# A change to a kernel

A Trainium2 kernel in raw Bass. Each change is traced through the code before it is run; then its result is given, and at the end why.

## The inputs

From the reference program:

~~~python
D_MODEL = 2048
BATCH = 1
SEQ = 256
DEPTH = 2
PLE_DIM = 256
N_BRANCH = 3
BRANCH_W = D_MODEL // 2
W_A = BRANCH_W
S5_GROUP = 16
S5_GROUPS = W_A // S5_GROUP
S5_STATE = 64
S5_DT_MIN = 0.001
S5_DT_MAX = 0.1
W_B = BRANCH_W
HY_ORDER = 2
HY_EMB = 33
HY_FF = 64
HY_DECAY_TARGET = 0.01
HY_FAST_DECAY = 0.3
HY_SLOW_DECAY = 1.5
MLA_HEADS = BRANCH_W // 128
MLA_NOPE = 128
MLA_ROPE = 64
MLA_V = 128
MLA_Q_LORA = D_MODEL // 4
MLA_KV_LORA = D_MODEL // 4
W_C = MLA_HEADS * MLA_V
ROPE_BASE = 10000.0
Q_BLOCK = 128
LN_EPS = 1e-5
RMS_EPS = 1e-6
DEEPNORM_ALPHA = (2 * DEPTH) ** 0.25
DEEPNORM_BETA = (8 * DEPTH) ** -0.25
SPLIT_SIZES = (W_A, W_A, 3 * W_B, W_B, MLA_Q_LORA, MLA_KV_LORA, MLA_ROPE, W_C,
               N_BRANCH * D_MODEL, D_MODEL)
N_IN = sum(SPLIT_SIZES)
kernel_name = "hybrid_s5_hyena_mla_deepnorm_encoder"
~~~

The reference program's inputs, by name, type and shape:

~~~text
x: float32 [1, 256, 2048]
p: float32 [2, 1, 256, 256]
positions: int32 [1, 256]
w_in: float32 [2, 2048, 16448]
s5_lambda_re: float32 [2, 2, 64, 64]
s5_lambda_im: float32 [2, 2, 64, 64]
s5_log_dt: float32 [2, 2, 64]
s5_b_re: float32 [2, 2, 64, 64, 16]
s5_b_im: float32 [2, 2, 64, 64, 16]
s5_c_re: float32 [2, 2, 64, 16, 64]
s5_c_im: float32 [2, 2, 64, 16, 64]
s5_d: float32 [2, 1024]
s5_w_glu: float32 [2, 1024, 1024]
s5_b_glu: float32 [2, 1024]
hy_conv_w: float32 [2, 3, 3072]
hy_conv_b: float32 [2, 3072]
hy_w1: float32 [2, 33, 64]
hy_b1: float32 [2, 64]
hy_w2: float32 [2, 64, 64]
hy_b2: float32 [2, 64]
hy_freq: float32 [2, 2, 64]
hy_w3: float32 [2, 64, 4096]
hy_b3: float32 [2, 4096]
hy_bias: float32 [2, 2, 1024]
mla_q_norm: float32 [2, 512]
mla_w_uq: float32 [2, 512, 1536]
mla_kv_norm: float32 [2, 512]
mla_w_ukv: float32 [2, 512, 2048]
w_lift: float32 [2, 3, 1024, 2048]
w_out: float32 [2, 2048, 2048]
w_ple: float32 [2, 256, 2048]
ln_g: float32 [2, 2048]
ln_b: float32 [2, 2048]
~~~

## The kernel

This version passes the check below. Parts that the changes do not touch are left out, as marked.

~~~python
import math
from contextlib import ExitStack
import numpy as np
import concourse.bass as bass
from concourse import mybir
F32 = mybir.dt.float32
F32R = mybir.dt.float32r
I32 = mybir.dt.int32
ALU = mybir.AluOpType
ACT = mybir.ActivationFunctionType
AX = mybir.AxisListType.X
P = 128
# ... lines 13 to 24 left out
CHUNKS = 4
CW = 512
# ... lines 27 to 42 left out
PI_2 = float(np.float32(np.float64(round((TWO_PI - PI_1) * 2 ** 21)) / 2 ** 21))
# ... lines 44 to 84 left out
    before = sum(FILLS[s][bank] for s in STAGES[:STAGES.index(stage)])
# ... lines 86 to 88 left out
def columns(*parts):
    at, out = 0, {}
    for name, n in parts:
        out[name] = (at, at + n)
        at += n
    return out, at
LP, LP_N = columns(("lam_re", COLS), ("lam_im", COLS), ("log_dt", COLS), ("d4", WT * PAIRS), ("b_glu", WT),
                   ("conv_w0", 24), ("conv_w1", 24), ("conv_w2", 24), ("conv_b", 24), ("hy_bias", 16),
# ... lines 97 to 103 stand in the diff
    def did(self, ins):
        ins.then_inc(self.sem, 1)
        self.n += 1
    def wait(self, back=0):
        self.eng.wait_ge(self.sem, self.base + (self.n - back))
# ... lines 109 to 113 left out
        base, n, per = self.outer
# ... lines 115 to 118 left out
def trunk(nc, x, blocks, lp, ln, bc, w1, w2, b3, decay, feats, pT, pos, angles, consts, out):
    with ExitStack() as ctx:
        def sb(name, cols, parts=P, dt=F32):
            return ctx.enter_context(nc.sbuf_tensor(name, [parts, cols], dt))
        def sem(name):
            return ctx.enter_context(nc.semaphore(name))
        XX = sb("XX", 2 * DT * T, dt=F32R)
        XH, XL = XX[:, 0:DT * T], XX[:, DT * T:2 * DT * T]
        ring = sb("ring", RING * HALF)
        WH, WL = sb("WH", BLK, dt=F32R), sb("WL", BLK, dt=F32R)
# ... lines 129 to 134 stand in the diff
        SM = sb("SM", 8)
        arena_at = nc.sbuf_base
        ARENA = nc.alloc_sbuf_tensor_at("ARENA", [P, 130 * T + T // 2], F32, offset=arena_at)
        def area(at, n):
            return ARENA[:, at * T:(at + n) * T]
        def parts(name, at, n):
            return nc.alloc_sbuf_tensor_at(name, [P, n * T], F32R, offset=arena_at + at * T * 4)[:]
# ... lines 142 to 145 left out
        def con(name):
            return CON[:, CP[name][0]:CP[name][1]]
# ... lines 148 to 154 left out
        dft_cos, dft_sin = con("cos").rearrange("p (k f) -> p k f", k=2), con("sin").rearrange("p (k f) -> p k f", k=2)
        idft_cos, idft_sin = con("icos"), con("isin")
        ident, ones, half_pi, token4 = con("ident"), con("ones"), ANG[:, 1:2], con("token4")
        PROJ = area(1, 64)
        PROJt = split(PROJ, 64)
        U = area(65, 8)
        Ut = split(U, WT)
        BC_AT = 49 * T
        U4 = area(73, 8)
        T1, T2, V = area(65, 4), area(69, 4), area(81, 4)
        SP = area(85, 5)[:, 0:16 * SEG]
        TH, R4, RR = (area(85, 5)[:, 16 * SEG + i * COLS:16 * SEG + (i + 1) * COLS] for i in range(3))
        E, ET, F, M = area(90, 8), area(98, 4), area(102, 10), area(112, 2)
        CS, RT = area(116, 4), area(120, 2)
        LE, GT = area(122, 2), area(124, 3)[:, 0:COLS * 10]
        BK = ARENA[:, 126 * T + T // 2:130 * T + T // 2]
        Y4 = area(0, 1)
        UP = [(ET if m < 4 else BK)[:, m % 4 * T:(m % 4 + 1) * T] for m in range(WT)]
        SP0 = area(25, 3)
        LRAW, GRAW = area(65, 3)[:, 0:640], area(68, 3)[:, 0:640]
        PA, PB = area(71, 1), area(72, 1)
        YAH, YAL, SIG = parts("YAH", 73, 8), parts("YAL", 81, 8), area(89, 8)
        SQ = area(121, 8)
        RS = area(113, 2)
        PR = area(71, 2)
        ROT = area(65, 4)
        ROOTS = [area(117 + i, 1) for i in range(4)]
        PT = area(89, 4)
        KT, VV = area(93, 4), area(97, 8)
# ... lines 184 to 190 stand in the diff
        SUM = area(117, 4)
        H1, W1, W2, FE, ARG = area(0, 1), area(69, 1)[:, 0:P], area(69, 1)[:, P:2 * P], area(70, 1), [area(41, 1), area(42, 1), area(67, 1)]
        H2 = area(129, 1)
        YCH, YCL, YBH, YBL = parts("YCH", 73, 8), parts("YCL", 51, 8), parts("YBH", 105, 8), parts("YBL", 113, 8)
        MIX, PLE = area(25, 16), area(65, 16)
        PLEt = split(PLE, DT)
        GA, LM = split(area(65, 2), 2), split(area(67, 2), 2)
        PTI = area(45, 2)
        MIXH, MIXL = parts("MIXH", 90, 16), parts("MIXL", 106, 16)
        RES = area(0, 16)
        RESt = split(RES, DT)
        XN = area(41, 16)
        STATS = area(122, 1)
        def tiles(buf, at, n, w=T):
            return buf[:, at:at + n * w].rearrange("p (n w) -> p n w", w=w)
        bank = [ctx.enter_context(nc.psum_tensor(f"bank{b}", [P, CW], F32)) for b in range(8)]
        w_loaded = [sem(f"w_loaded{s}") for s in range(RING)]
        w_used = [sem(f"w_used{s}") for s in range(RING)]
        wh_ready = [sem(f"wh_ready{q}") for q in range(4)]
        parts_used = [sem(f"parts_used{q}") for q in range(4)]
        xh_ready, xl_ready = sem("xh_ready"), sem("xl_ready")
        yh_ready, yl_ready = sem("yh_ready"), sem("yl_ready")
        psum_full = [sem(f"psum_full{b}") for b in range(8)]
        psum_free = [sem(f"psum_free{b}") for b in range(8)]
# ... lines 215 to 222 stand in the diff
        half_angles, tanh_ready = sem("half_angles"), sem("tanh_ready")
        us_written, us_landed, u4_loaded = sem("us_written"), sem("us_landed"), sem("u4_loaded")
        moved = sem("moved")
        e_ready, bk_ready = sem("e_ready"), sem("bk_ready")
        frac_ready, phase_ready = sem("frac_ready"), sem("phase_ready")
        f_ready, m_ready, s_ready = sem("f_ready"), sem("m_ready"), sem("s_ready")
        ys_written, y4_free, y_loaded = sem("ys_written"), sem("y4_free"), sem("y_loaded")
        gelu_ready, z_ready, glu_done = sem("gelu_ready"), sem("z_ready"), sem("glu_done")
        sq_ready, latent_ready, qk_ready = sem("sq_ready"), sem("latent_ready"), sem("qk_ready")
        max_ready, prob_ready = sem("max_ready"), sem("prob_ready")
        arg_ready, hid_ready = sem("arg_ready"), sem("hid_ready")
        taps_ready, abs_ready, ed_ready = sem("taps_ready"), sem("abs_ready"), sem("ed_ready")
        sums_ready = sem("sums_ready")
        z_in, yf_ready, yb_ready = sem("z_in"), sem("yf_ready"), sem("yb_ready")
        mix_ready, ples_ready = sem("mix_ready"), sem("ples_ready")
        root_ready = sem("root_ready")
        var_ready, res_ready = sem("var_ready"), sem("res_ready")
        stored = sem("stored")
# ... lines 241 to 243 left out
        def load_number(layer, block_, turn=0, per=0):
# ... lines 245 to 247 left out
        def split_number(layer, block_, turn=0, per=0):
# ... lines 249 to 262 left out
        def make_wh(act, half, layer, *which):
            act.wait_ge(w_loaded[slot(which[0], half)], load_number(layer, *which) * 16)
            for q in (2 * half, 2 * half + 1):
                act.wait_ge(parts_used[q], split_number(layer, *which))
                nc.scalar.activation(wh[q], raw(which[0], q), ACT.Copy).then_inc(wh_ready[q], 1)
        def make_wl_quarter(q, layer, *which):
            nc.vector.wait_ge(wh_ready[q], split_number(layer, *which))
            nc.vector.tensor_tensor(wl[q], raw(which[0], q), wh[q].bitcast(F32),
                                    ALU.subtract).then_inc(w_used[slot(which[0], q // 2)], 1)
        def make_wl(eng, vec, layer, *which, halves=(0, 1)):
            for half in halves:
                for q in (2 * half, 2 * half + 1):
                    eng.wait_ge(wh_ready[q], split_number(layer, *which))
                    vec.tensor_tensor(wl[q], raw(which[0], q), wh[q].bitcast(F32),
                                      ALU.subtract).then_inc(w_used[slot(which[0], half)], 1)
# ... lines 278 to 299 left out
        def _(pool):
# ... lines 301 to 306 left out
            pool.sem_inc(y4_free, 1)
            with pool.Fori(0, DEPTH) as layer:
# ... lines 309 to 311 left out
                pool.dma_start(area(49, 16), bc[layer]).then_inc(bc_loaded, 16)
                for m in range(WT):
# ... lines 314 to 316 left out
                    pool.sem_inc(us_landed, 1)
# ... lines 318 to 320 left out
                with pool.Fori(0, WT) as ct:
# ... lines 322 to 324 left out
                    pool.sem_inc(y4_free, 1)
                    by_pair = y_scratch[ct].rearrange("(t g) (q c) -> q g t c", t=STEP, q=PAIRS)
                    for q in range(PAIRS):
                        pool.dma_start(split(U4[32 * q:32 * q + 32, bass.ds(ct * T, T)], STEP), by_pair[q]).then_inc(y_loaded, 16)
                pool.wait_ge(yl_ready, layer * 4 + 1)
# ... lines 330 to 343 stand in the diff
                        pool.wait_ge(psum_free[7], read_out(layer, "hyc", 7, hyc(0, "inv", 1)))
                    pool.sem_inc(dec_free, 1)
                    pool.dma_start(DEC, decay[c]).then_inc(dec_loaded, 16)
                pool.wait_ge(yb_ready, layer * 8 + 8)
                pool.wait_ge(x_loaded[GROUPS - 1], 16)
# ... lines 349 to 364 left out
        def _(dve):
# ... lines 366 to 406 left out
            for i in range(GROUPS):
                dve.wait_ge(xh_ready, i + 1)
                v.tensor_tensor(group(XL, i), group(RES, i), group(XH, i).bitcast(F32), ALU.subtract).then_inc(xl_ready, 1)
# ... lines 410 to 414 left out
            with dve.Fori(0, DEPTH) as layer:
# ... lines 416 to 458 left out
                st.did(v.tensor_tensor(S[6], S[6], S[7], ALU.subtract)); st.wait()
# ... lines 460 to 471 left out
                st.did(v.tensor_tensor(lr[2], PA[:, 0:COLS], PB[:, 0:COLS], ALU.subtract)); st.wait()
# ... lines 473 to 476 left out
                def product(a, b, o, n, minus, plus):
# ... lines 478 to 481 left out
                    st.did(v.tensor_tensor(o_r, pa, pb, ALU.subtract)); st.wait()
# ... lines 483 to 515 left out
                with dve.Fori(0, WT) as ct:
# ... lines 517 to 540 left out
                    rows = [slice(64 * g, 64 * g + 64) for g in range(2)]
# ... lines 542 to 544 left out
                    for g in range(2):
                        v.tensor_tensor(own(E, 0, g), flat(half(T1, 0), g), flat(half(T1, 1), g), ALU.subtract).then_inc(e_ready, 1)
# ... lines 547 to 560 left out
                    v.tensor_tensor(half(CS, 1), half(T2, 1), half(T2, 0), ALU.subtract).then_inc(frac_ready, 1)
# ... lines 562 to 579 left out
                    for g in range(2):
                        v.scalar_tensor_tensor(out=own(F, 1, g), in0=flat(ft[0], g), scalar=-1.0, in1=flat(ft[1], g),
                                               op0=ALU.mult, op1=ALU.subtract).then_inc(f_ready, 1)
# ... lines 583 to 627 left out
                    v.tensor_tensor(state(0), by_seg(half(V, 0)), by_seg(half(T2, 1)), ALU.subtract).then_inc(s_ready, 1)
# ... lines 629 to 634 left out
                    st.did(v.tensor_tensor(split(V[:, 0:T], PAIRS), split(U4[:, bass.ds(ct * T, T)], PAIRS),
                                           PAR[:, bass.ds(ct * PAIRS + LP["d4"][0], PAIRS)].unsqueeze(2).to_broadcast([P, PAIRS, HOPS]), ALU.mult))
# ... lines 637 to 664 left out
                def rotate(x1, x2, n, o1, o2, t1, t2):
                    cb, sb_ = (c.unsqueeze(1).to_broadcast([P, n, T]) for c in (cosr, sinr))
                    st.did(v.tensor_tensor(t1, x1, cb, ALU.mult))
                    st.did(v.tensor_tensor(t2, x2, sb_, ALU.mult)); st.wait()
                    st.did(v.tensor_tensor(o1, t1, t2, ALU.subtract)); st.wait()
                    st.did(v.tensor_tensor(t1, x1, sb_, ALU.mult))
                    st.did(v.tensor_tensor(t2, x2, cb, ALU.mult)); st.wait()
                    v.tensor_tensor(o2, t1, t2, ALU.add).then_inc(qk_ready, 1)
# ... lines 673 to 680 left out
                v.tensor_tensor(YAL, U, YAH.bitcast(F32), ALU.subtract).then_inc(yl_ready, 1)
# ... lines 682 to 684 left out
                dve.wait_ge(qk_ready, layer * 2 + 2)
                for i in range(2):
                    full(i, "mla", 10)
                    if i:
                        dve.wait_ge(hid_ready, layer * 2 + 1)
# ... lines 690 to 697 stand in the diff
                def short_conv(m):
                    u, o = PROJt[:, m, :], bct[:, m, :]
                    if m:
                        dve.wait_ge(z_in, layer * ZIN + m)
# ... lines 702 to 706 left out
                for h in range(HEADS):
# ... lines 708 to 731 left out
                        make_wl(dve, v, layer, lift_a(3 * h + 3))
                    else:
                        for half in range(2):
                            s_ = slot(B_W3, half)
# ... lines 736 to 741 stand in the diff
                        free(v.tensor_tensor(split(MIX, DT)[:, 2 * h + b, :], GA[:, b, :], bank[2 + b][:, 0:T], ALU.mult), 2 + b)
                for b in (2, 3):
                    out_of(b, "lifta", 7)
                out_of(7, "mla", 7)
                make_wl(dve, v, layer, B_LIFT + 24)
                def taps_out(o, c):
                    n = lambda q: hyc(o, "taps", c, 4 + q)
                    dve.wait_ge(dec_loaded, layer * (16 * CHUNKS) + (o * 2 + c + 1) * 16)
                    for q in range(4):
                        full(4 + q, "hyc", n(q))
                        free(v.tensor_tensor(hh[:, q, :], bank[4 + q][:, :], DEC[:, (q % 2) * CW:(q % 2 + 1) * CW], ALU.mult), 4 + q)
                    out_of(6, "hyc", n(2))
                    v.memset(hh[0:1, 2, :], 0.0).then_inc(taps_ready, 1)
                def even_odd(o, c):
                    out_of(7, "hyc", hyc(o, "taps", c))
                    dve.wait_ge(taps_ready, layer * CHUNKS + (o * 2 + c + 1))
                    if c:
                        full(7, "hyc", hyc(o, "dft", 0))
                    f, b = HH[:, 0:2 * CW], HH[:, 2 * CW:4 * CW]
                    st.did(v.tensor_tensor(ED[:, 0:2 * CW], f, b, ALU.add))
                    v.tensor_tensor(ED[:, 2 * CW:4 * CW], b, f, ALU.subtract).then_inc(ed_ready, 1)
                def sums(o, c):
                    dve.wait_ge(abs_ready, layer * CHUNKS + (o * 2 + c + 1))
                    st.did(v.tensor_tensor(HH[:, 0:2 * CW], HH[:, 0:2 * CW], HH[:, 2 * CW:4 * CW], ALU.add)); st.wait()
                    v.tensor_tensor(SUM[:, c * CW:(c + 1) * CW], HH[:, 0:CW], HH[:, CW:2 * CW], ALU.add).then_inc(sums_ready, 1)
                def unfold(o, c):
                    for im, b in ((0, 6), (1, 7)):
                        f = fit if im else frt
                        even, odd = f[:, 0, c * CW:(c + 1) * CW], f[:, 1, c * CW:(c + 1) * CW]
# ... lines 771 to 773 left out
                        if im:
                            ins = v.tensor_tensor(odd, odd, bank[b][:, :], ALU.subtract)
                        else:
                            ins = v.tensor_tensor(odd, bank[b][:, :], odd, ALU.subtract)
# ... lines 778 to 780 left out
                def product(o, m, half):
# ... lines 782 to 785 left out
                    oc = slice(half * CW, (half + 1) * CW)
                    fr, fi = frt[:, m, oc], fit[:, m, oc]
                    t1, t3 = TM[:, 0:CW], TM[:, CW:2 * CW]
# ... lines 789 to 797 left out
                    st.did(v.tensor_tensor(yimt[:, m, oc], yimt[:, m, oc], t3, ALU.subtract))
                    st.wait()
                def fold(o, half):
                    oc = slice(half * CW, (half + 1) * CW)
# ... lines 802 to 832 left out
                for k in range(24):
# ... lines 834 to 837 left out
                    if s_ == 1 and o == 0:
                        dve.wait_ge(yh_ready, layer * 4 + 2)
                        v.tensor_tensor(YCL, YC, YCH.bitcast(F32), ALU.subtract).then_inc(yl_ready, 1)
# ... lines 841 to 863 left out
                v.tensor_tensor(YBL, BC[:, 0:WT * T], YBH.bitcast(F32), ALU.subtract).then_inc(yl_ready, 1)
# ... lines 865 to 879 left out
                for m in range(10):
                    make_wl(dve, v, layer, B_PLE + m + 1)
                    if m == 1:
                        dve.wait_ge(yh_ready, layer * 4 + 4)
                        v.tensor_tensor(MIXL, MIX, MIXH.bitcast(F32), ALU.subtract).then_inc(yl_ready, 1)
# ... lines 885 to 921 left out
                def normalise(g, t):
                    xn = XN[:, (t * 4 + g) * CW:(t * 4 + g + 1) * CW]
                    free(v.tensor_scalar(xn, bank[2 * g + t][:, :], moments[t][:, 0:1], var[t], ALU.subtract, ALU.mult), 2 * g + t)
                def low_part(i):
                    dve.wait_ge(xh_ready, layer * GROUPS + (GROUPS + i + 1))
                    v.tensor_tensor(group(XL, i), group(RES, i), group(XH, i).bitcast(F32), ALU.subtract).then_inc(xl_ready, 1)
# ... lines 928 to 961 left out
        def _(act):
# ... lines 963 to 969 left out
            for i in range(GROUPS):
                act.wait_ge(x_loaded[i], 16)
                a.activation(group(XH, i), group(RES, i), ACT.Copy).then_inc(xh_ready, 1)
            with act.Fori(0, DEPTH) as layer:
# ... lines 974 to 984 left out
                for m in range(WT):
                    if m:
                        for half in range(2):
                            make_wh(act, half, layer, B_AX + m + 1)
                    full(m % 2, "ax", m // 2)
                    by_step = UP[m].rearrange("p (t c) -> p t c", t=STEP)
# ... lines 991 to 996 stand in the diff
                act.wait_ge(tanh_ready, layer * 3 + 3)
                with act.Fori(0, WT) as ct:
                    st.enter(ct, ACT_S5_STEPS)
                    def evict(j):
                        full(j % 2, "s5", ct * 4 + j // 2)
                        a.activation(PROJ[:, bass.ds(ct * (8 * T) + j * T, T)], bank[j % 2][:, T:2 * T], ACT.Copy).then_inc(moved, 1)
                    def turned(q):
                        b = 4 + q % 2
                        full(b, "s5", ct * 3 + q // 2)
                        free(a.activation(ET[:, q % 2 * CW:(q % 2 + 1) * CW], bank[b][:, :], ACT.Copy), b)
                    def copies(q):
                        for d in range(2):
                            first = (STEP - 1) * (1 - d) * 32
                            src = E.rearrange("p (r n c) -> p r n c", r=2, c=P)[:, :, d * PAIRS + q, first:first + 32].unsqueeze(2).to_broadcast([P, 2, STEP, 32])
                            dst = BK[:, (q % 2) * CW + d * 2 * P:(q % 2) * CW + (d + 1) * 2 * P].rearrange("p (r t c) -> p r t c", r=2, t=STEP)
                            a.activation(dst, src, ACT.Copy).then_inc(bk_ready, 1)
                    def window(g, t):
                        rows = slice(32 * t, 32 * t + 32)
                        src = bank[4 + g][rows, :].rearrange("p (q c) -> p q c", q=2)[:, :, (3 - t) * 32:(7 - t) * 32]
                        return a.activation(M[rows, g * T:(g + 1) * T].rearrange("p (q c) -> p q c", q=2), src, ACT.Copy)
# ... lines 1017 to 1028 left out
                    cos_, sin_ = CS[:, 0:CW], CS[:, CW:2 * CW]
# ... lines 1030 to 1035 left out
                    rate = lambda at: R4[:, bass.ds(ct * 8 + at, PAIRS)].unsqueeze(2).to_broadcast([P, PAIRS, HOPS - 1])
                    a.activation(rts[:, 0:PAIRS, 1:HOPS], rate(0), ACT.Copy)
                    a.activation(rts[:, PAIRS:8, 0:HOPS - 1], rate(PAIRS), ACT.Copy).then_inc(phase_ready, 1)
# ... lines 1039 to 1084 left out
                for m in range(12):
# ... lines 1086 to 1089 left out
                    free(a.activation(dst, bank[m % 2][:, 0:T], ACT.Copy), m % 2)
                act.wait_ge(glu_done, layer * 8 + 8)
                a.activation(YAH, U, ACT.Copy).then_inc(yh_ready, 1)
                for m in range(8):
                    full(m % 2, "mla", 6 + m // 2)
                    free(a.activation(tiles(KN, 0, 8)[:, m, :], bank[m % 2][:, 0:T], ACT.Copy), m % 2)
                for t in range(2):
                    for tok in range(2):
                        full(2 + tok, "mla", t)
                        free(a.activation(VV[:, tok * W + t * CW:tok * W + (t + 1) * CW], bank[2 + tok][:, :], ACT.Copy), 2 + tok)
                    act.wait_ge(arg_ready, layer * 2 + (t + 1))
                    a.activation(H2 if t else H1, ARG[2], ACT.Sin).then_inc(hid_ready, 1)
                for h in range(HEADS):
# ... lines 1103 to 1109 left out
                    for b in range(2):
                        for half in range(2):
                            make_wh(act, half, layer, lift_a(3 * h + 1 + b))
                        if h == b == 0:
                            act.wait_ge(qk_ready, layer * 2 + 2)
                        full(b, "lifta", h)
                        act.wait_ge(psum_free[2 + b], nth(layer, "lifta", 2 + b, h))
# ... lines 1117 to 1122 stand in the diff
                    o, s_ = k // 12, k % 12
                    make_wh(act, 0, layer, B_LIFT + 24 + k + 1)
                    if k == 0:
                        out_of(7, "mla", 7)
                        full(3, "lifta", 7)
                        a.activation(YCH, YC, ACT.Copy).then_inc(yh_ready, 1)
                    if s_ in (1, 4):
                        c = s_ // 3
                        act.wait_ge(ed_ready, layer * CHUNKS + (o * 2 + c + 1))
                        a.activation(HH, HH, ACT.Abs).then_inc(abs_ready, 1)
                    if s_ in (2, 5):
                        c = s_ // 3
                        for im in range(2):
                            full(4 + im, "hyc", hyc(o, "dft", c, 4 + im))
                            dst = (FIM if im else FRE).rearrange("p (m c) -> p m c", m=2)[:, 1, c * CW:(c + 1) * CW]
                            free(a.activation(dst, bank[4 + im][:, :], ACT.Copy), 4 + im)
                    if s_ == 6:
                        for q in range(4):
                            full(4 + q, "hyc", hyc(o, "turn", 0, 4 + q))
                            free(a.activation(ZT[:, q * CW:(q + 1) * CW], bank[4 + q][:, :], ACT.Copy), 4 + q)
# ... lines 1143 to 1149 left out
                a.activation(YBH, BC[:, 0:WT * T], ACT.Copy).then_inc(yh_ready, 1)
# ... lines 1151 to 1159 left out
                for m in range(10):
# ... lines 1161 to 1164 left out
                    if m == 0:
                        act.wait_ge(mix_ready, layer * 32 + 32)
                        a.activation(MIXH, MIX, ACT.Copy).then_inc(yh_ready, 1)
# ... lines 1168 to 1183 left out
                for g in range(GROUPS):
# ... lines 1185 to 1192 left out
                    a.activation(group(XH, g), group(RES, g), ACT.Copy).then_inc(xh_ready, 1)
                st.end()
        @block.tensor
        def _(pe):
            mm = nc.tensor.matmul
            for b in range(8):
                pe.sem_inc(psum_free[b], 1)
            for q in range(4):
                pe.sem_inc(parts_used[q], 1)
            with pe.Fori(0, DEPTH) as layer:
# ... lines 1203 to 1206 left out
                def done(ins, b):
                    ins.then_inc(psum_full[b], 1)
# ... lines 1209 to 1372 left out
                for m in range(12):
                    w = unsplit(B_Q + m // 4)
                    take_bank(m % 2, "mla", m // 2)
                    done(column(w, bank[m % 2][:, 0:T], cq, LORA_T, w0=4 * (m % 4)), m % 2)
                    if m % 4 == 3:
                        used(B_Q + m // 4)
                for m in range(8):
                    w = unsplit(B_K + m // 4)
                    take_bank(m % 2, "mla", 6 + m // 2)
                    done(column(w, bank[m % 2][:, 0:T], ckv, LORA_T, w0=4 * (m % 4)), m % 2)
# ... lines 1383 to 1386 left out
                done(mm(bank[0][:, 0:T], W1[0:33, :], FE[0:33, :], start=True, stop=True), 0)
                for half in range(2):
                    w = unsplit(B_V + half).rearrange("p (k c) -> p k c", k=4)
                    for t in range(2):
                        take_bank(2 + t, "mla", half)
                        for i in range(LORA_T):
                            ins = mm(bank[2 + t][:, :], ckv(i)[:, t * P:(t + 1) * P], w[:, i, :], start=(i == 0), stop=(i == LORA_T - 1))
                            if i < LORA_T - 1:
                                release(ins)
                        done(ins, 2 + t)
# ... lines 1397 to 1399 left out
                done(mm(bank[1][:, 0:T], W2[0:64, :], H1[0:64, :], start=True, stop=True), 1)
                pe.wait_ge(qk_ready, layer * 2 + 2)
# ... lines 1402 to 1406 left out
                for h in range(HEADS):
                    r = slice(32 * (h % 4), 32 * (h % 4) + 32)
                    for i in range(2):
                        s = bank[4 + i][:, 0:T]
                        tok = slice(i * P, (i + 1) * P)
                        take_bank(4 + i, "mla", 1 + h)
                        release(mm(s, qn[:, h, tok], kn[:, h, :], start=True, stop=False))
                        release(mm(s, qt[r, h // 4, tok], kt[r, 0, :], start=False, stop=False))
                        done(mm(s, qt[r, 2 + h // 4, tok], kt[r, 1, :], start=False, stop=True), 4 + i)
# ... lines 1416 to 1418 left out
                    for i in range(2):
                        pe.wait_ge(prob_ready, layer * 16 + (h * 2 + i + 1))
                        for kt_ in range(2):
                            ins = nc.tensor.transpose(bank[6][:, kt_ * T + i * P:kt_ * T + (i + 1) * P],
                                                      PR[:, i * T + kt_ * P:i * T + (kt_ + 1) * P], ident)
                    done(ins, 6)
# ... lines 1425 to 1428 left out
                    for k in range(2):
                        ins = mm(bank[7][:, 0:T], VV[:, k * W + h * P:k * W + (h + 1) * P],
                                 PT[:, (h % 2) * 2 * T + k * T:(h % 2) * 2 * T + (k + 1) * T], start=(k == 0), stop=(k == 1))
                    done(ins, 7)
                    if h == 0:
                        pe.wait_ge(yl_ready, layer * 4 + 1)
                    for i in range(2):
                        take_bank(2 + i, "lifta", h)
                        done(half_block(bank[2 + i][:, 0:T], i, split(YAH, WT), split(YAL, WT), True, True, lift_a(3 * h + 2)), 2 + i)
                settle()
                bct = tiles(BC, 0, 24)
                yft = [b.rearrange("p (m c) -> p m c", m=2) for b in (YRE, YIM)]
                def taps(o, c):
                    if o == c == 0:
# ... lines 1443 to 1455 stand in the diff
                    for j in range(8):
                        ins = mm(bank[6][:, j:j + 1], SUM[:, j * P:(j + 1) * P], ones[:, 0:1], start=True, stop=True)
                        if j < 7:
                            release(ins)
                    done(ins, 6)
                def filter_dft(o, c):
                    pe.wait_ge(ed_ready, layer * CHUNKS + (o * 2 + c + 1))
                    for q in range(4):
# ... lines 1464 to 1466 left out
                        done(mm(bank[4 + q][:, :], tab, ED[:, (im * 2 + t) * CW:(im * 2 + t + 1) * CW], start=True, stop=True), 4 + q)
                def turn_z(o):
                    pe.wait_ge(z_in, layer * ZIN + (32 if o else 24))
                    for q in range(4):
                        t, half = q // 2, q % 2
                        take_bank(4 + q, "hyc", hyc(o, "turn", 0, 4 + q))
                        for j in range(4):
                            ins = nc.tensor.transpose(bank[4 + q][:, j * P:(j + 1) * P], bct[:, half * 4 + j, t:T:2], ident)
                            if j < 3:
                                release(ins)
                        done(ins, 4 + q)
                def forward(o, m, half):
                    for q in range(4):
                        out_of(4 + q, "hyc", hyc(o, "turn", 0, 4 + q))
                    for s_, tab in enumerate((dft_cos, dft_sin)):
                        b = 4 + 2 * half + s_
                        take_bank(b, "hyc", hyc(o, "fwd", m, b))
                        for t in range(2):
                            ins = mm(bank[b][:, :], tab[:, t, m * P:(m + 1) * P],
                                     ZT[:, t * W + half * CW:t * W + (half + 1) * CW], start=(t == 0), stop=(t == 1))
                            if t == 0:
                                release(ins)
                        done(ins, b)
                def inverse(o, n):
                    pe.wait_ge(yf_ready, layer * 8 + (o * 4 + 2 * n + 2))
                    for c in range(4 * n, 4 * n + 4):
                        b = 4 + c % 4
                        take_bank(b, "hyc", hyc(o, "inv", n, b))
                        for k in range(4):
                            odd, r = k // 2, k % 2
                            cols = slice(odd * P, (odd + 1) * P)
                            ins = mm(bank[b][:, cols], yft[r][:, odd ^ r, c * P:(c + 1) * P], (idft_sin if r else idft_cos)[:, cols],
# ... lines 1499 to 1501 left out
                        done(ins, b)
                def lift_blocks(stage, n, b, hi, lo, first, *which):
# ... lines 1504 to 1509 left out
                    for i in range(2):
                        take_bank(2 + i, stage, n)
                        done(half_block(bank[2 + i][:, 0:T], i, hi, lo, True, True, *which), 2 + i)
# ... lines 1513 to 1589 left out
                for g in range(GROUPS):
                    for b in (2 * g, 2 * g + 1):
                        take_bank(b, "out", 1)
                    for m in range(4 * g, 4 * g + 4):
                        b = 2 * g + m // 2 % 2
                        for t in range(2):
                            at = (m % 2 * 2 + t) * P
                            ins = nc.tensor.transpose(bank[b][:, at:at + P], XN[:, t * D + m * P:t * D + (m + 1) * P], ident)
                        if m % 2:
                            done(ins, b)
def block_of(tiles_):
    return np.concatenate(tiles_, axis=1)
def column_tiles(w, cols):
    return [w[k:k + P, cols] for k in range(0, w.shape[0], P)]
def weight_blocks(w_in, w_glu, w_uq, w_ukv, w3, w_lift, w_ple, w_out):
    seg = lambda at, m: slice(at + m * P, at + (m + 1) * P)
# ... lines 1606 to 1611 left out
    out += [block_of(column_tiles(w_in, np.tile(np.arange(32), 4) + c_kr + 32 * i)) for i in range(2)]
# ... lines 1613 to 1615 left out
    heads = np.arange(HEADS)[:, None]
    q_cols = [192 * h + np.arange(P) for h in range(HEADS)]
    for half in range(2):
        for g in range(2):
            q_cols.append((192 * heads[4 * g:4 * g + 4] + 128 + 32 * half + np.arange(32)).reshape(-1))
    out += [block_of(sum((column_tiles(w_uq, q_cols[m + i]) for i in range(4)), [])) for m in range(0, 12, 4)]
    out += [block_of(sum((column_tiles(w_ukv, 256 * (m + i) + np.arange(P)) for i in range(4)), [])) for m in range(0, 8, 4)]
    for half in range(2):
        v_cols = (256 * heads[4 * half:4 * half + 4] + 128 + np.arange(P)).reshape(-1)
        out.append(block_of(column_tiles(w_ukv, v_cols)))
    lift = []
    for n in range(3):
        for m in range(0, DT, 2):
            lift += [block_of(column_tiles(w_in, seg(gates + n * D, m + i))) for i in range(2)]
            lift.append(block_of(sum((column_tiles(w_lift[n], seg(0, m + i)) for i in range(2)), [])))
    out.insert(B_LIFT0, lift[0])
    out += lift[1:24]
    out.append(np.concatenate([w3[:, :2 * W], w3[:, 2 * W:]], axis=0))
    out += lift[48:] + lift[24:48]
    out += [block_of(column_tiles(w_in, seg(ple, m))) for m in range(6, DT)]
    last = [block_of([w_out[k * P:(k + 1) * P, g * CW:(g + 1) * CW] for k in range(4 * j, 4 * j + 4)])
            for g in range(GROUPS) for j in range(4)]
    out.append(last[0])
# ... lines 1639 to 1642 left out
def feature_tiles(a):
    return np.ascontiguousarray(np.moveaxis(a.reshape(-1, P), 1, 0))
def shape_constants():
    con = np.zeros((P, CP_N), np.float32)
    def put(name, a):
        con[:, CP[name][0]:CP[name][1]] = a
    t, f = np.arange(T)[:, None], np.arange(T)[None, :]
    ang = 2 * np.pi * (f + 0.5) * t / (2 * T)
    fold = lambda a: a[by_parity].reshape(2, P, T).transpose(1, 0, 2).reshape(P, 2 * T)
    order = np.concatenate([np.arange(P), 255 - np.arange(P)])
    by_parity = np.concatenate([np.arange(0, T, 2), np.arange(1, T, 2)])
    put("cos", fold(np.cos(ang)[:, order]))
    put("sin", fold(np.sin(ang)[:, order]))
    put("icos", np.cos(ang.T)[:P, by_parity] / T)
    put("isin", -np.sin(ang.T)[:P, by_parity] / T)
# ... lines 1658 to 1663 stand in the diff
    n_ch = 2 * W
    tl = np.linspace(0.0, 1.0, T, dtype=np.float32)[:, None]
    w = np.float32(2.0 * math.pi) * np.arange(T, dtype=np.float32)[:, None] / np.float32(T)
    bands = np.linspace(1e-4, 15, 16, dtype=np.float32)[None, :]
    feats = np.concatenate([tl, np.cos(bands * w), -np.sin(bands * w)], axis=-1).astype(np.float32)
    deltas = np.linspace(math.log(0.01) / 1.5, math.log(0.01) / 0.3, n_ch, dtype=np.float32)
    decay = np.exp(-tl * np.abs(deltas)).astype(np.float32)
    decay = decay[by_parity].reshape(2, P, CHUNKS, CW).transpose(2, 1, 0, 3).reshape(CHUNKS, P, 2 * CW)
    return con, angles, np.ascontiguousarray(feats[by_parity].T), np.ascontiguousarray(decay)
def kernel(x, p, positions, w_in, s5_lambda_re, s5_lambda_im, s5_log_dt, s5_b_re, s5_b_im, s5_c_re, s5_c_im,
# ... lines 1674 to 1677 left out
    def tile_rows(a):
        return np.ascontiguousarray(np.moveaxis(a.reshape(T, -1, P), (2, 1), (0, 1)).reshape(P, -1))
    def states(a):
        return a.reshape(DIRS, WT, PAIRS, 2, STATE).transpose(3, 4, 1, 0, 2).reshape(P, COLS)
    def pair_rows(a):
        return np.tile(a.reshape(WT * PAIRS, 2 * 16).T, (STEP, 1))
    arrays = {k: np.asarray(v) for k, v in dict(
        x=x, p=p, positions=positions, w_in=w_in, lre=s5_lambda_re, lim=s5_lambda_im, ldt=s5_log_dt, b_re=s5_b_re,
        b_im=s5_b_im, c_re=s5_c_re, c_im=s5_c_im, d=s5_d, w_glu=s5_w_glu, b_glu=s5_b_glu, conv_w=hy_conv_w,
        conv_b=hy_conv_b, w1=hy_w1, b1=hy_b1, w2=hy_w2, b2=hy_b2, freq=hy_freq, w3=hy_w3, b3=hy_b3, bias=hy_bias,
# ... lines 1688 to 1690 left out
    con, angles, feats, decay = shape_constants()
    blocks, lp, ln, bc, b3 = [], [], [], [], []
    for l in range(DEPTH):
        blocks.append(weight_blocks(i["w_in"][l], i["w_glu"][l], i["w_uq"][l], i["w_ukv"][l], i["w3"][l],
# ... lines 1695 to 1697 left out
        lp.append(np.concatenate(
            [states(i["lre"][l]), states(i["lim"][l]), states(ldt), pair_rows(i["d"][l]), feature_tiles(i["b_glu"][l])]
            + [feature_tiles(i["conv_w"][l, k]) for k in range(3)]
            + [feature_tiles(i[k][l]) for k in ("conv_b", "bias", "q_norm", "kv_norm")]
            + [twice(i["b1"][l]), twice(i["b2"][l]), twice(i["freq"][l, 0]), twice(i["freq"][l, 1])], axis=1))
        ln.append(np.concatenate([feature_tiles(i[k][l]) for k in ("ln_g", "ln_b")], axis=1))
        b = np.stack([i["b_re"][l], i["b_im"][l]]).reshape(2, DIRS, WT, PAIRS, 2, STATE, 16)
# ... lines 1705 to 1711 stand in the diff
        "lp": np.stack(lp + lp[:1]), "ln": np.stack(ln), "bc": np.stack(bc),
        "w1": np.concatenate([i["w1"], i["w1"]], axis=2), "w2": np.concatenate([i["w2"], i["w2"]], axis=2), "b3": np.stack(b3),
        "decay": decay, "feats": feats,
        "pT": np.stack([tile_rows(i["p"][l, 0]) for l in range(DEPTH)]),
        "pos": np.broadcast_to(i["positions"], (P, T)),
        "angles": angles, "consts": con,
# ... lines 1718 to 1726 left out
    return np.moveaxis(y.reshape(P, DT, T), (0, 1), (2, 1)).reshape(1, T, D)
~~~

## The check

Each version is built for the chip and then run in the instruction-level simulator with its race detector on. The run must end, and the outputs must be finite and agree with the reference within bounds. A version can fail by a data race, a semaphore race, a deadlock, NaN or inf, wrong values, a read of memory that it has not written, or a refusal by the build. The simulator fills memory that was never written with NaN and refuses most reads of bytes that still belong to an earlier tile.

## Change 1, to the kernel above

~~~diff
--- before.py
+++ after.py
@@ -97,7 +97,7 @@
                    ("q_norm", 4), ("kv_norm", 4),
                    ("b1", 1), ("b2", 1), ("freq0", 1), ("freq1", 1))
 CP, CP_N = columns(("cos", 2 * T), ("sin", 2 * T), ("icos", T), ("isin", T), ("token4", HOPS),
-                   ("ident", P), ("ones", P))
+                   ("ident", P), ("ones", P), ("pick", 8))
 class Steps:
     def __init__(self, eng, sem, layer, per_layer, first=0):
         self.eng, self.sem, self.base, self.n, self.per = eng, sem, layer * per_layer + first, 0, per_layer
@@ -129,6 +129,7 @@
         CON = sb("CON", CP_N)
         PAR = sb("PAR", LP_N)
         LNP = sb("LNP", 2 * DT)
+        PICK = sb("PICK", 8, dt=F32R)
         ANG = sb("ANG", 2)
         ROPE = sb("ROPE", 2 * T)
         NS = sb("NS", 16)[:]
@@ -184,7 +185,8 @@
         QN, QR, QT, KN = area(105, 8), area(113, 4), area(117, 4), area(121, 8)
         YC = area(51, 8)
         BC = area(0, 24)
-        HH, ED, W3S, B3 = area(81, 8), area(89, 8), area(121, 8), area(41, 2)
+        HH, ED, W3S = area(81, 8), area(89, 8), area(121, 8)
+        B3, B3R = area(113, 2)[0:64, :], parts("B3R", 41, 2)[0:64, :]
         FRE, FIM = area(97, 8), area(105, 8)
         YIM, DEC = area(113, 8), area(113, 4)
         ZT, YRE, TM = HH, ED, area(69, 4)
@@ -215,8 +217,9 @@
         x_loaded = [sem(f"x_loaded{i}") for i in range(GROUPS)]
         consts_loaded, pos_loaded, params_loaded, bc_loaded = sem("consts_loaded"), sem("pos_loaded"), sem("params_loaded"), sem("bc_loaded")
         setup_step, zeroed, b3_free = sem("setup_step"), sem("zeroed"), sem("b3_free")
+        pick_ready = sem("pick_ready")
         late_loaded = sem("late_loaded")
-        b3_loaded, b3_cleared = sem("b3_loaded"), sem("b3_cleared")
+        b3_loaded, b3_high, b3_ready = sem("b3_loaded"), sem("b3_high"), sem("b3_ready")
         dec_loaded, dec_free = sem("dec_loaded"), sem("dec_free")
         dve_step, act_step = sem("dve_step"), sem("act_step")
         rope_arg, rope_ready = sem("rope_arg"), sem("rope_ready")
@@ -330,14 +333,13 @@
                 pool.dma_start(W1[0:33, :], w1[layer]).then_inc(late_loaded, 16)
                 pool.dma_start(W2[0:64, :], w2[layer]).then_inc(late_loaded, 16)
                 pool.dma_start(FE[0:33, :], feats).then_inc(late_loaded, 16)
+                pool.wait_ge(qk_ready, layer * 2 + 2)
+                pool.sem_inc(b3_free, 1)
+                pool.dma_start(B3, b3[layer]).then_inc(b3_loaded, 16)
+                pool.wait_ge(b3_ready, layer + 1)
                 for c in range(CHUNKS):
-                    if c:
+                    if c in (1, 3):
                         pool.wait_ge(psum_free[7], read_out(layer, "hyc", 7, hyc((c - 1) // 2, "taps", (c - 1) % 2)))
-                    else:
-                        pool.wait_ge(b3_cleared, layer + 1)
-                    pool.sem_inc(b3_free, 1)
-                    for d in range(2):
-                        pool.dma_start(B3[64 * d:64 * d + 1, :], b3[layer, c, d:d + 1, :]).then_inc(b3_loaded, 16)
                     if c == 0:
                         pool.wait_ge(psum_full[5], nth(layer, "mla", 5, 8))
                     elif c == 2:
@@ -690,8 +692,6 @@
                     free(v.tensor_scalar(ARG[0], bank[i][:, 0:T], par(f"b{i + 1}"), par(f"freq{i}"), ALU.add, ALU.mult), i)
                     out_of(i, "mla", 10)
                     round_phase(dve, st, *ARG, arg_ready)
-                dve.wait_ge(arg_ready, layer * 2 + 2)
-                v.memset(B3, 0.0).then_inc(b3_cleared, 1)
                 bct = tiles(BC, 0, 24)
                 hh = HH.rearrange("p (q c) -> p q c", q=4)
                 frt, fit, yret, yimt = (b.rearrange("p (m c) -> p m c", m=2) for b in (FRE, FIM, YRE, YIM))
@@ -736,6 +736,9 @@
                             dve.wait_ge(w_loaded[s_], load_number(layer, B_W3) * 16)
                             v.tensor_copy(W3S[:, half * HALF:(half + 1) * HALF], slots[s_]).then_inc(w_used[s_], 2)
                     short_conv(3 * h + 2)
+                    if h == 1:
+                        dve.wait_ge(b3_high, layer + 1)
+                        v.tensor_tensor(B3R[32:64, :], B3[32:64, :], B3R[32:64, :].bitcast(F32), ALU.subtract).then_inc(b3_ready, 1)
                     for b in range(2):
                         out_of(b, "lifta", h)
                         full(2 + b, "lifta", h)
@@ -991,6 +994,7 @@
                     a.activation(by_step, bank[m % 2][:, T:2 * T].rearrange("p (c t) -> p t c", t=STEP), ACT.Copy).then_inc(moved, 1)
                     if m == 1:
                         act.wait_ge(consts_loaded, 16)
+                        a.activation(PICK[:], con("pick"), ACT.Copy).then_inc(pick_ready, 1)
                     if 1 <= m < 5:
                         clear = (E[:, 0:4 * T], E[:, 4 * T:8 * T], F[:, 0:5 * T], F[:, 5 * T:10 * T])[m - 1]
                         a.activation(clear, CON[:, 0:clear.shape[1]], ACT.Copy, scale=0.0).then_inc(zeroed, 1)
@@ -1117,6 +1121,10 @@
                         free(a.activation(GA[:, b, :], bank[b][:, 0:T], ACT.Sigmoid), b)
                     for half in range(2) if h < HEADS - 1 else ():
                         make_wh(act, half, layer, lift_a(3 * h + 3))
+                    if h == 0:
+                        act.wait_ge(b3_loaded, layer * 16 + 16)
+                        act.wait_ge(arg_ready, layer * 2 + 2)
+                        a.activation(B3R, B3, ACT.Copy).then_inc(b3_high, 1)
                 for half in range(2):
                     make_wh(act, half, layer, B_LIFT + 24)
                 for k in range(24):
@@ -1443,13 +1451,15 @@
                         pe.wait_ge(hid_ready, layer * 2 + 2)
                         for half in range(2):
                             pe.wait_ge(w_used[slot(B_W3, half)], load_number(layer, B_W3) * 2)
-                    pe.wait_ge(b3_loaded, layer * (32 * CHUNKS) + (o * 2 + c + 1) * 32)
+                        pe.wait_ge(pick_ready, layer + 1)
+                        pe.wait_ge(b3_ready, layer + 1)
                     for q in (0, 2, 1, 3):
                         d, t = q // 2, q % 2
                         rows = slice(64 * d, 64 * d + 64)
                         take_bank(4 + q, "hyc", hyc(o, "taps", c, 4 + q))
                         release(mm(bank[4 + q][:, :], H2[rows, t * P:(t + 1) * P], W3S[rows, (o * 2 + c) * CW:(o * 2 + c + 1) * CW], start=True, stop=False))
-                        done(mm(bank[4 + q][:, :], ones[rows, :], B3[rows, :], start=False, stop=True), 4 + q)
+                        pick = PICK[0:64, (o * 2 + c) * 2 + d:(o * 2 + c) * 2 + d + 1].to_broadcast([64, P])
+                        done(mm(bank[4 + q][:, :], pick, B3R, start=False, stop=True), 4 + q)
                 def tap_sums(o):
                     pe.wait_ge(sums_ready, layer * CHUNKS + (o * 2 + 2))
                     take_bank(6, "hyc", hyc(o, "sums", 0, 6))
@@ -1658,6 +1668,7 @@
     put("token4", STEP * np.arange(HOPS))
     put("ident", np.eye(P))
     put("ones", 1.0)
+    put("pick", np.arange(P)[:, None] % 32 + 64 * (np.arange(P)[:, None] >= 64) == np.arange(8))
     half = 32
     inv = np.float32(10000.0) ** (-np.arange(half, dtype=np.float32) / np.float32(half))
     angles = np.stack([np.tile(inv, 4), np.full(P, HALF_PI, np.float32)], axis=1).astype(np.float32)
@@ -1705,7 +1716,9 @@
         c = np.stack([i["c_re"][l], i["c_im"][l]]).reshape(2, DIRS, WT, PAIRS, 2, 16, STATE)
         both = np.stack([b.transpose(4, 5, 2, 0, 1, 3, 6), c.transpose(4, 6, 2, 0, 1, 3, 5)], axis=3)
         bc.append(both.reshape(P, -1))
-        b3.append(i["b3"][l].reshape(2, CHUNKS, CW).transpose(1, 0, 2))
+        rows = np.zeros((64, CW), np.float32)
+        rows[0:8] = rows[32:40] = i["b3"][l].reshape(2, CHUNKS, CW).transpose(1, 0, 2).reshape(8, CW)
+        b3.append(rows)
     given = {
         "x": tile_rows(i["x"][0]),
         "blocks": np.stack(blocks).reshape(DEPTH, BLOCKS, P, 2, HALF).transpose(0, 1, 3, 2, 4),
~~~

### Trace

1. Hunks in order.
   - `CP` gains `("pick", 8)`.
   - `PICK` is a new [128, 8] F32R tensor.
   - `B3` moves to `area(113, 2)[0:64]`. `B3R`, an F32R view of 64 rows, takes areas 41 and 42.
   - `pick_ready`, `b3_high` and `b3_ready` are added, and `b3_cleared` goes.
   - Pool now issues one `B3` DMA per layer after `qk_ready`, then waits for `b3_ready`. Its `psum_free[7]` wait stays for c = 1 and 3.
   - DVE loses its `arg_ready` wait and memset, and gains a subtract at h == 1.
   - ACT gains the `PICK` copy at m == 1 and the `B3R` copy at the end of h == 0.
   - PE waits once for `pick_ready` and `b3_ready`, and uses `pick` and `B3R` as operands in banks 4 to 7.
   - The host adds the pick table and packs `b3` as [64, 512] rows.

2. Does the selection give the right bias? For p in 0..63 the host value is `p % 32 == j`, so column j holds ones in rows j and 32 + j. Rows 64 and up compare values of at least 64 with 0..7, giving zero. Arithmetic binds before `==`, so the shape is [128, 8]. The packed row is chunk*2 + d, because the array is transposed to (CHUNKS, 2, CW) and reshaped to 8 rows. PE uses column `(o * 2 + c) * 2 + d`: 0 for the first chunk with d = 0, 3 for o=0,c=1,d=1, and 7 for o=1,c=1,d=1. The match is exact.

3. Are the precision parts right? ACT writes all 64 rows of `B3R` rounded from `B3`. Rows 0..7 hold the high part, and rows 32..39 hold the same values. DVE then writes rows 32..63 as `B3 - B3R.bitcast(F32)`, the low part. Column j sums high and low. The zero rows stay zero, and every row of `B3` is written by the DMA, so no NaN enters. The subtract's inputs and output all start at partition 32.

4. Operands. `pick` is [64, 128] with step 0 and `B3R` is [64, 512], both F32R and both from partition 0. Both are produced by ACT or DVE with an F32R output. The output is one 512-float bank. A zero step on a stationary operand lies along the free dimension; the Trainium skill does not say that it is refused.

5. Who writes `PICK` first? ACT waits `consts_loaded` 16 before copying `con("pick")`, then increments `pick_ready`, reaching 1 in layer 0 and 2 in layer 1. PE waits for `layer + 1`. The layer-1 rewrite follows ACT's `full(1, "ax", 0)` of that layer. PE reached that matmul after its layer-0 reads, and the Trainium skill's TensorE page states that matmuls complete in program order. Closed.

6. Is `B3` at areas 113-114 free when the DMA starts? `QR` occupies 113..116 and feeds the rotation. `rotate` waits after its last x reads, then its final add increments `qk_ready`; two per layer match the pool wait of `layer * 2 + 2`. PE's scores read `qt` and `qn`, with `QT` at 117 and `QN` ending at 112. `RS` also starts at 113; its uses are in left-out lines.

7. Can `DEC`, areas 113..116, overwrite `B3` before it is read? Pool waits `b3_ready` >= layer + 1 ahead of the chunk loop. That increment follows the DVE read, which follows `b3_high`, so the ACT read is also finished. `YIM` starts later still. Closed.

8. Is `B3R` at areas 41-42 free? These are `ARG[0]` and `ARG[1]`. ACT waits `arg_ready` `layer * 2 + 2` before the copy, the end of the second `round_phase`. The heads' convolutions read `PROJt` m = 0..23, which is areas 1..24, and write `BC` areas 0..23. `MIX` ends at area 40. `PTI` starts at 45, and `XN` at 41 comes after the taps. Closed.

9. Do the new waits form a cycle? Pool needs `qk_ready` from DVE before the heads. ACT at the end of h = 0 needs only that DMA and `arg_ready`. DVE at h = 1 needs ACT's end of h = 0, which needs DVE's h = 0 work and PE's gate result. Pool then waits for DVE at h = 1 before `DEC`, which formerly also awaited `psum_full[5]` at count 8 of the heads. No printed wait before h = 1 depends on a later pool operation.

10. Semaphore values. `b3_loaded` receives 16 per layer and is waited at 16 and 32, with one DMA in flight. `b3_high` and `b3_ready` rise by one per layer. Exact counts hold in both layers.

11. What of the removed waits? For c = 2, pool no longer waits for taps (0, 1) on bank 7, but it waits for `hyc(0, "inv", 1)` on bank 7, which is a later read-out. For c = 1 and 3 the wait remains. The DVE memset guarded only the old `B3` rows. Its removed `arg_ready` wait concerns `ARG[2]` at area 67; the next printed user, `LM`, is much later.

12. Do the two matmuls of a tap group collide? For q = 2, bank 6 first receives `H2[64:128]` with `W3S[64:128]`, then `PICK[0:64]` with `B3R`, so row tiles 64 and 0 write one bank. Before, both used rows 64..127. The Trainium skill's PSUM page warns that two TensorE writes from different row tiles of one mode into one bank and quadrant collide. Between them stands `release(...)`, whose body is left out, so whether it orders them is undecided. The scores also pass 128-row then 32-row matmuls through `release` into one bank, though in different modes. The same question holds for q = 3, bank 7.

13. Accumulation: `start=True` on the first and `stop=True` on the second cover the same 512 columns and 128 partitions, so the sum is kept. Space: `PICK` and `CON` together grow by 64 bytes per partition; `RING` is left out, so no total can be formed.

14. The selection, lifetimes and counts close. The riskiest new access is the row-tile change within banks 6 and 7, where the printed guard is `release` around the first matmul, together with the statement that matmuls complete in program order. Nothing printed establishes a certain failure. The forecast is a pass, with the remaining weight on a reported race in those banks.

Verdict before the run: it passes the check (chance of passing: 70 in 100).

### Result

The version failed with a data race.

~~~text
PsumBankConflict: PSUM bank conflict (core 0): PE WRITE(bank6) and the earlier PE WRITE(bank6) both use PSUM bank 6, partitions 0-31, and nothing orders them: the earlier instruction is PE instruction #4269 and engine PE is only synchronized with PE instructions through #4266. PSUM collision: two Tensor Engine matmuls from different row tiles (stationary operands at SBUF partitions 64 and 0, tiling mode 64x128) write the same PSUM bank quadrant (partitions 0-127 and 0-127) without ordering. The PE array runs different row tiles of one tiling mode concurrently; on trn2 this is NRT error 1004 (PSUM_COLLISION) at 4 or more fp32 columns per matmul and silently wrong sums at 1-2 columns.
Prior Instruction I-9596 :  PE Matmult wait:S[psum_free6]>=R[PE_tmp_9514] out=[dt.float32@bank6_set:[[512, 128], [1, 512]]] in=[dt.float32@ARENA_49_set+2169088:[[33408, 64], [1, 512]], dt.float32@ARENA_49_set+2171136:[[33408, 64], [1, 128]]] start_tensor_calc=True stop_tensor_calc=False tile_size=(64, 128) tile_position=(64, 0) 
Current Instruction I-9597 :  PE Matmult out=[dt.float32@bank6_set:[[512, 128], [1, 512]]] in=[dt.float32r@B3R_52_set:[[512, 64], [1, 512]], dt.float32r@PICK_set+1:[[8, 64], [0, 128]]] start_tensor_calc=False stop_tensor_calc=True tile_size=(64, 128) tile_position=(0, 0)  update:S[psum_full6]++1
~~~

## Trying a fix

Step 12 found this. For q = 2, `H2[rows]` starts at partition 64 and `PICK[0:64]` at 0; both write bank 6 in mode 64x128. Evidently `release` does not order #4269 before its successor. Bank 7 shares the slip. Both operands should follow `rows`.

~~~diff
--- before.py
+++ after.py
@@ -187,5 +187,5 @@
         BC = area(0, 24)
         HH, ED, W3S = area(81, 8), area(89, 8), area(121, 8)
-        B3, B3R = area(113, 2)[0:64, :], parts("B3R", 41, 2)[0:64, :]
+        B3, B3R = area(113, 2), parts("B3R", 41, 2)
         FRE, FIM = area(97, 8), area(105, 8)
         YIM, DEC = area(113, 8), area(113, 4)
@@ -337,5 +337,5 @@
                 pool.sem_inc(b3_free, 1)
                 pool.dma_start(B3, b3[layer]).then_inc(b3_loaded, 16)
-                pool.wait_ge(b3_ready, layer + 1)
+                pool.wait_ge(b3_ready, layer * 2 + 2)
                 for c in range(CHUNKS):
                     if c in (1, 3):
@@ -739,5 +739,6 @@
                     if h == 1:
                         dve.wait_ge(b3_high, layer + 1)
-                        v.tensor_tensor(B3R[32:64, :], B3[32:64, :], B3R[32:64, :].bitcast(F32), ALU.subtract).then_inc(b3_ready, 1)
+                        for low in (slice(32, 64), slice(96, 128)):
+                            v.tensor_tensor(B3R[low, :], B3[low, :], B3R[low, :].bitcast(F32), ALU.subtract).then_inc(b3_ready, 1)
                     for b in range(2):
                         out_of(b, "lifta", h)
@@ -1453,5 +1454,5 @@
                             pe.wait_ge(w_used[slot(B_W3, half)], load_number(layer, B_W3) * 2)
                         pe.wait_ge(pick_ready, layer + 1)
-                        pe.wait_ge(b3_ready, layer + 1)
+                        pe.wait_ge(b3_ready, layer * 2 + 2)
                     for q in (0, 2, 1, 3):
                         d, t = q // 2, q % 2
@@ -1459,6 +1460,6 @@
                         take_bank(4 + q, "hyc", hyc(o, "taps", c, 4 + q))
                         release(mm(bank[4 + q][:, :], H2[rows, t * P:(t + 1) * P], W3S[rows, (o * 2 + c) * CW:(o * 2 + c + 1) * CW], start=True, stop=False))
-                        pick = PICK[0:64, (o * 2 + c) * 2 + d:(o * 2 + c) * 2 + d + 1].to_broadcast([64, P])
-                        done(mm(bank[4 + q][:, :], pick, B3R, start=False, stop=True), 4 + q)
+                        pick = PICK[rows, (o * 2 + c) * 2 + d:(o * 2 + c) * 2 + d + 1].to_broadcast([64, P])
+                        done(mm(bank[4 + q][:, :], pick, B3R[rows, :], start=False, stop=True), 4 + q)
                 def tap_sums(o):
                     pe.wait_ge(sums_ready, layer * CHUNKS + (o * 2 + 2))
@@ -1669,5 +1670,5 @@
     put("ident", np.eye(P))
     put("ones", 1.0)
-    put("pick", np.arange(P)[:, None] % 32 + 64 * (np.arange(P)[:, None] >= 64) == np.arange(8))
+    put("pick", np.arange(P)[:, None] % 32 == np.arange(8))
     half = 32
     inv = np.float32(10000.0) ** (-np.arange(half, dtype=np.float32) / np.float32(half))
@@ -1719,5 +1720,5 @@
         rows = np.zeros((64, CW), np.float32)
         rows[0:8] = rows[32:40] = i["b3"][l].reshape(2, CHUNKS, CW).transpose(1, 0, 2).reshape(8, CW)
-        b3.append(rows)
+        b3.append(np.concatenate([rows, rows]))
     given = {
         "x": tile_rows(i["x"][0]),
~~~

Both matmuls of every tap group now use one row tile, 0 or 64, as the passing kernel did. Each half holds high and low bias parts once, so the sum is unchanged. The two subtracts raise `b3_ready` to 2 and 4, which both waits match. No column space is added. The new risk is a left-out use of partitions 64 to 127 in areas 113 and 114, or a later fault hidden by this one. Chance of passing: 85 in 100.

The patched version passed the check.

The run confirms that the shared row tile ends the conflict reported in bank 6 and leaves none in bank 7, and that left-out users of partitions 64 to 127 in areas 113 and 114 do not break the check; the patched version was not run on a chip. This cures the fault without a new wait between the matmuls. It gives up the 64-row `B3` and the single subtract. A semaphore wait between the two writes could also serve.

## Why change 1 failed

The PSUM page of the Trainium skill gives the rule: different row tiles of one tiling mode may not write one bank and quadrant unless software orders them. Before the change, `ones[rows, :], B3[rows, :]` kept the bias matmul on the row tile of the first matmul for every q. On a chip, the page gives error 1004 for such a pair at 512 columns.

The trace in hindsight. Step 12 left the pair "undecided" because the body of `release` is left out, and step 14 then rested on "matmuls complete in program order". The PSUM page denies that this suffices across row tiles: it says that software must synchronize them, and it reports measured collisions. The printed lines already leaned to a race: `release` wraps the first matmul, and no `pe.wait_ge` stands between it and the `mm` under `done`. The comparison with the scores gave no support either, since step 12 itself noted different modes there, while here both are 64 rows.

Step 11 holds on bank 7: the printed pool hunk ends with `elif c == 2:`, and the next printed line of the kernel is the wait on bank 7 for `hyc(0, "inv", 1)`. The removed `arg_ready` wait stood directly before `v.memset(B3, 0.0)`, which wrote areas 41 and 42, that is `ARG[0]` and `ARG[1]`. ACT now makes that wait before it writes `B3R` there. Step 4 accepted the step-0 stationary operand, and the patched version, which keeps it, was built and passed. The check found no second fault behind the first.

To carry over. When a change moves the operands of a matmul to other partitions, compare its row tile, for each loop index, with that of every neighbouring matmul that writes the same bank and quadrant, in its accumulation group or outside it. If they differ within one tiling mode, look for a wait between the writes, as program order on TensorE is not enough.
